# A change to a kernel

A Trainium2 kernel in raw Bass. Each change is traced through the code before it is run; then its result is given, and at the end why.

## The inputs

From the reference program:

~~~python
D_MODEL = 1024
BATCH = 1
SEQ = 1024
DEPTH = 1
N_MIXERS = 4
EPS = 1e-6
LN_EPS = 1e-5
CHUNK = 128
D_FF = 4 * D_MODEL
GM_WIDTH = 2 * D_MODEL
GM_GROUPS = 8
GM_GDIM = GM_WIDTH // GM_GROUPS
S5_WIDTH = D_MODEL
S5_GROUP = 16
S5_GROUPS = S5_WIDTH // S5_GROUP
S5_STATE = 64
S5_DT_MIN = 1e-3
S5_DT_MAX = 1e-1
RET_HEADS = max(4, D_MODEL // 256)
RET_DK = D_MODEL // RET_HEADS
RET_DV = 2 * RET_DK
RET_QD = RET_HEADS * RET_DK
RET_VD = RET_HEADS * RET_DV
ROPE_BASE = 10000.0
SC_WIDTH = D_MODEL
CONV_WIDTH = 3
kernel_name = "interleaved_hybrid_gmlp_s5_retnet_shortconv"
~~~

The reference program's inputs, by name, type and shape:

~~~text
x: float32 [1, 1024, 1024]
norm1_g: float32 [1, 1024]
norm2_g: float32 [1, 1024]
mlp_w1: float32 [1, 1024, 4096]
mlp_w2: float32 [1, 4096, 1024]
final_g: float32 [1024]
a_w_in: float32 [1, 1024, 4096]
a_ln_g: float32 [1, 2048]
a_ws: float32 [1, 8, 128, 128]
a_bs: float32 [1, 8, 128]
a_w_out: float32 [1, 2048, 1024]
b_w_in: float32 [0, 1024, 1024]
b_log_dt: float32 [0, 64]
b_a_re: float32 [0, 64, 64]
b_a_im: float32 [0, 64, 64]
b_b_re: float32 [0, 64, 64, 16]
b_b_im: float32 [0, 64, 64, 16]
b_c_re: float32 [0, 64, 16, 64]
b_c_im: float32 [0, 64, 16, 64]
b_d: float32 [0, 1024]
b_w_glu: float32 [0, 1024, 2048]
c_w_in: float32 [0, 1024, 6144]
c_gn_g: float32 [0, 2048]
c_w_out: float32 [0, 2048, 1024]
d_w_in: float32 [0, 1024, 3072]
d_conv_w: float32 [0, 3, 1, 1024]
d_w_out: float32 [0, 1024, 1024]
~~~

## The kernel

This version passes the check below. Parts that the changes do not touch are left out, as marked.

~~~python
from contextlib import ExitStack
import concourse.bass as bass
from concourse import mybir
F32 = mybir.dt.float32
F32R = mybir.dt.float32r
ALU = mybir.AluOpType
ACT = mybir.ActivationFunctionType
P = 128
T = 1024
D = 1024
W = 2 * D
F = 4 * D
GROUPS = 8
NB = 512
# ... lines 15 to 18 left out
QT = NB // P
# ... lines 20 to 28 left out
STEPPED = {0: [], 4: ["a11", "a12", "s2", "a22"]}
REGIONS = ["a11", "a12", "a22", "s2", "s3", "s4", "s1"]
# ... lines 31 to 41 left out
def unit_double(d, pos, k):
    return (112 if d == 0 else 280 + 56 * (d - 1)) + 8 * pos + k
# ... lines 44 to 65 left out
def trunk(nc, x, norm1_g, norm2_g, mlp_w1, mlp_w2, final_g, a_w_in, a_ln_g, a_ws, a_bs, a_w_out, out):
# ... lines 67 to 73 left out
    with ExitStack() as ctx:
        def at(name, shape, offset, dt=F32):
            return nc.alloc_sbuf_tensor_at(name, shape, dt, offset=offset)
        def sem(name):
            return ctx.enter_context(nc.semaphore(name))
        BASE = 4224
        REGION = 16384
        HALF = 8192
# ... lines 82 to 86 left out
        def region(name):
            return BASE + REGION * REGIONS.index(name)
        high = {s: at(f"{s}_high", [P, QT, NB], region(s), F32R) for s in REGIONS}
        low = {s: at(f"{s}_low", [P, QT, NB], region(s) + HALF, F32R) for s in REGIONS}
        raw_a11 = at("raw_a11", [P, QT, NB], region("s3"))
        raw_a21 = at("raw_a21", [P, QT, NB], region("s3") + HALF)
        raw_s3 = at("raw_s3", [P, QT, NB], region("s3") + HALF)
        raw_a12 = at("raw_a12", [P, QT, NB], region("s4"))
        raw_s2 = at("raw_s2", [P, QT, NB], region("s4") + HALF)
        raw_s4 = at("raw_s4", [P, QT, NB], region("s4") + HALF)
        raw_s1 = at("raw_s1", [P, QT, NB], region("s1") + HALF)
        raw_a22 = at("raw_a22", [P, QT, NB], region("a22") + HALF)
        raw_of = {"a12": raw_a12, "s2": raw_s2, "s1": raw_s1, "s3": raw_s3, "s4": raw_s4, "a22": raw_a22}
        quad_a11 = at("quad_a11", [P, 4 * QT, P], region("a11"))
        quad_a21 = at("quad_a21", [P, 4 * QT, P], region("a22") + HALF)
        quad_a12 = at("quad_a12", [P, 4 * QT, P], region("s2"))
        quad_a22 = at("quad_a22", [P, 4 * QT, P], region("s2") + HALF)
        junk = at("junk", [P, 4, NB], region("s1"))
        junk_low = at("junk_low", [P, 4, NB], region("a22"))
        memory = at("left_and_right", [P, (r_at - BASE) // 2048, NB], BASE)
        def view(offset, blocks):
            first = (offset - BASE) // 2048
            return memory[:, first:first + blocks, :]
        quarter = [view(q_at + HALF * i, QT) for i in range(4)]
        pair_b11 = view(region("s2"), 2 * QT)
        pair_b12 = view(region("s3"), 2 * QT)
        pair_b22 = view(region("s4"), 2 * QT)
        pair_t2 = view(region("s1"), 2 * QT)
        left3 = view(region("a22"), QT)
        rows = at("rows", [P, MT, D], r_at)
        block_of = {"c11": rows[:, 0:4, 0:NB], "c12": rows[:, 0:4, NB:], "c21": rows[:, 4:8, 0:NB],
                    "c22": rows[:, 4:8, NB:]}
        ring_high = [at(f"ring_high{e}", [P, NB], ring_at + 4096 * e, F32R) for e in range(4)]
# ... lines 120 to 126 left out
        gain_rows = at("gain_rows", [JT, P], v0_at + 4096 + 4 * P)
        ws_t = at("ws_t", [P, GROUPS, P], small_at)
        final_b = at("final_b", [P, D], small_at)
        bias = at("bias", [P, GROUPS, P], small_at + 4096)
        scratch = at("scratch", [P, 2, NB], small_at + HALF)
        tiny_at = [small_at + HALF + 4096]
        def tiny(name, shape):
            size = 4
            for s in shape[1:]:
                size *= s
            t = at(name, shape, tiny_at[0])
            tiny_at[0] += (size + 31) // 32 * 32
            return t
# ... lines 140 to 145 stand in the diff
        neg_g1 = tiny("neg_g1", [P, KT])
        x_sq = tiny("x_sq", [P, 2, MT])
        x_ms = tiny("x_ms", [P, MT])
        x_rms = tiny("x_rms", [P, MT])
        x_rstd = tiny("x_rstd", [P, MT])
        ln_stats = tiny("ln_stats", [P, MT, 4, 6])
        ln_mv = tiny("ln_mv", [P, MT, 2])
        ln_ve = tiny("ln_ve", [P, MT])
        ln_std = tiny("ln_std", [P, MT])
        ln_rstd = tiny("ln_rstd", [P, MT])
        ln_shift = tiny("ln_shift", [P, MT])
        y_sq = tiny("y_sq", [P, 2, MT])
# ... lines 158 to 193 left out
        x_landed = {b: sem(f"x_landed_{b}") for b in ("a11_left", "a11_right", "a12", "a21", "a22")}
# ... lines 195 to 204 left out
        final_landed = sem("final_landed")
        g2_landed = sem("g2_landed")
# ... lines 207 to 213 stand in the diff
        out_stored = sem("out_stored")
        last_stored = sem("last_stored")
# ... lines 216 to 219 left out
        low_done = sem("low_done")
        combo_high = sem("combo_high")
        combo_low = sem("combo_low")
        combo_sum = sem("combo_sum")
# ... lines 224 to 268 left out
        def left_index(d, half):
            b = left_buffer(d, half)
            if b == 2:
                return (region("a22") - BASE) // 2048
            return (q_at - BASE) // 2048 + 4 * ((0 if d == 0 else 2) + b)
        def right_index(pos):
            place = {0: "s2", 1: "s2", 2: "s1", 3: "s4", 4: "s3", 5: "s2", 6: "s1"}[pos]
            return (region(place) - BASE) // 2048
# ... lines 277 to 280 left out
        def pair_of(d, pos, k):
            i = left_index(d, 2 * pos + k // 4) + k % 4
            j = right_index(pos) + k
# ... lines 284 to 289 stand in the diff
            eng.wait_ge(drained[bank], fill[what, bank] + 1)
        def y_final(eng, blk):
            for bank in set_of(slot_double(0, Y_FINAL[blk])):
                emptied(eng, ("double", 0, Y_FINAL[blk]), bank)
        def combo_count(n, s, k=3):
            if n == 0:
                return 4 if s == "a11" else 4 + COMBOS.index(s) + 1
            before = ["a11"] + COMBOS
# ... lines 298 to 304 stand in the diff
        @block.tensor
        def _(pe):
# ... lines 307 to 321 left out
            def single_unit(n, pos, k):
# ... lines 323 to 330 left out
                pe.wait_ge(low_done, unit(n, pos, k) + 1)
# ... lines 332 to 345 left out
            def double_unit(d, pos, k):
                pe.wait_ge(low_done, unit_double(d, pos, k) + 1)
                e = (k + 2) % 4
                left, right = (0, 1) if left_first(d, pos, k) else (1, 0)
# ... lines 350 to 357 left out
            def last_units():
                for m in range(4):
                    bank = set_of(slot_double(2, 6))[m]
                    c = slice(m * P, (m + 1) * P)
                    for k in range(4, 8):
                        if m == 0:
                            pe.wait_ge(low_done, unit_double(2, 6, k) + 1)
                        e = pair_entry(2, 6, k)
                        left, right = (0, 1) if left_first(2, 6, k) else (1, 0)
# ... lines 367 to 461 left out
        def _(sp):
            counts = {}
            def load(key, dst, src, signal, name):
                counts[name] = counts.get(name, 0) + 16
                landed[key] = (signal, counts[name])
                sp.dma_start(dst, src).then_inc(signal, 16)
# ... lines 468 to 476 left out
            def load_left(d, half):
# ... lines 478 to 481 left out
                dst = left3 if b == 2 else quarter[(0 if d == 0 else 2) + b]
# ... lines 483 to 486 left out
            def left_freed(d, half):
                if half >= 3:
                    old = half - 3
                    sp.wait_ge(low_done, unit_double(d, old // 2, 4 * (old % 2) + 3) + 1)
                elif d == 2:
                    old = half + 11
                    sp.wait_ge(low_done, unit_double(1, old // 2, 4 * (old % 2) + 3) + 1)
# ... lines 494 to 496 left out
                else:
                    n = 3 if d == 0 else 7
                    sp.wait_ge(low_done, unit(n, 4 + half, 3) + 1)
            def store_sum(n, s, src):
                sp.dma_start(sums_of(n, s), src).then_inc(sum_stored[s], 16)
# ... lines 502 to 509 left out
            def store_block(n, blk):
                block_ready(n, blk)
                if kind(n) == "v":
                    sp.dma_start(v_of(n, blk), block_of[blk]).then_inc(v_stored[blk], 16)
                else:
                    store_sum(n, {"c11": "a11", "c22": "a22", "c12": "a12"}[blk], block_of[blk])
            def store_s(n, i):
                s, src = [("s3", spare[:, :, :]), ("s1", block_of["c21"]), ("s2", block_of["c22"]),
# ... lines 518 to 533 left out
            def single(n):
# ... lines 535 to 541 left out
                if kind(n) == "u":
                    if prev in SUMMED:
                        sp.wait_ge(sum_stored["s3"], 16 * (SUMMED.index(prev) + 1))
# ... lines 545 to 547 left out
                if kind(n) == "u":
                    if prev in SUMMED:
                        sp.wait_ge(sum_stored["s1"], stored("s1", prev))
# ... lines 551 to 554 left out
                sp.wait_ge(low_done, unit(n, 3, 3) + 1)
# ... lines 556 to 575 left out
                if n not in (3, 7):
                    sp.wait_ge(low_done, unit(n, 4, 3) + 1)
# ... lines 578 to 580 left out
                    sp.wait_ge(low_done, unit(n, 5, 3) + 1)
# ... lines 582 to 592 left out
                if n not in (3, 7):
                    sp.wait_ge(low_done, unit(n, 6, 3) + 1)
# ... lines 595 to 604 left out
            def load_rows(d, blk):
                load(("rows", d, blk), block_of[blk],
                     {"c11": x_v[:, 0:4, 0:NB], "c12": x_v[:, 0:4, NB:], "c21": x_v[:, 4:8, 0:NB],
                      "c22": x_v[:, 4:8, NB:]}[blk] if d == 0 else y_of(blk), rows_landed[blk], f"rows_{blk}")
            def load_quads(b, blk, dst):
# ... lines 610 to 622 stand in the diff
                    load_left(d, half)
                if d < 2:
# ... lines 625 to 627 left out
                    left(2)
                    if d == 0:
                        left(4)
                    store_s(n, 0)
                    sp.wait_ge(sum_stored["a11"], last)
                    if d == 1:
                        sp.wait_ge(y_stored["c11"], 16)
# ... lines 635 to 639 left out
                    if d == 0:
# ... lines 641 to 644 left out
                        sp.wait_ge(low_done, unit_double(0, 1, 7) + 1)
# ... lines 646 to 670 left out
                if d > 0:
                    sp.wait_ge(low_done, unit_double(d, 1, 7) + 1)
# ... lines 673 to 676 left out
                if d == 0:
                    sp.wait_ge(t_summed, t_sum(3, 3))
                    load_weight(4, "b11")
                    sp.wait_ge(low_done, unit(3, 6, 3) + 1)
# ... lines 681 to 684 left out
                if d == 1:
                    sp.wait_ge(low_done, unit_double(1, 3, 7) + 1)
# ... lines 687 to 690 left out
                if d == 1:
                    sp.wait_ge(low_done, unit_double(1, 4, 7) + 1)
                    load_pair(2, "b12")
                if d == 0:
                    y_final(sp, "c12")
                    sp.dma_start(y_of("c12"), block_of["c12"]).then_inc(y_stored["c12"], 16)
# ... lines 697 to 699 left out
                left(12)
                if d == 1:
                    sp.wait_ge(low_done, unit_double(1, 5, 7) + 1)
# ... lines 703 to 705 left out
                left(13)
# ... lines 707 to 709 left out
                if d == 0:
                    y_final(sp, "c22")
# ... lines 712 to 724 stand in the diff
            load_x("a11_left", 0, 0, NB // 2)
            sp.dma_start(quarter[0][:, 0:1, :], weight(0, "b11")[:, 0:1, :]).then_inc(first_landed, 16)
            load_x("a11_right", 0, NB // 2, NB // 2)
            load(("b11", 0), quarter[0][:, 1:4, :], weight(0, "b11")[:, 1:4, :], quarter_landed[0], "quarter0")
            load_x("a12", 0, NB, NB)
            load_weight(0, "b12")
            load_x("a21", 4, 0, NB)
            load_x("a22", 4, NB, NB)
# ... lines 733 to 739 left out
            sp.dma_start(g2_fours[:, :, :], norm2_g.rearrange("a (h p j) -> p (a h) j", h=2, j=4)).then_inc(g2_landed, 16)
# ... lines 741 to 756 left out
        def _(act):
# ... lines 758 to 765 left out
            def split_high(n, pos, k):
# ... lines 767 to 773 left out
                if n == 4 and pos == 0 and k < 2:
                    act.wait_ge(unit_begun, done(unit_double(0, 6, 6)))
# ... lines 776 to 784 left out
            def split_pair_high(d, pos, k):
# ... lines 786 to 790 left out
                else:
                    act.wait_ge(*landed["left", d, 2 * pos + h])
# ... lines 793 to 804 left out
                elif (d, pos, k) == (2, 6, 7):
                    act.wait_ge(low_done, unit_double(2, 4, 7) + 1)
# ... lines 807 to 818 left out
            def evict_turned(blk, banks, steps=range(4)):
                dst = {"a11": raw_a11, "a12": raw_a12, "a21": raw_a21, "a22": raw_a22}[blk]
                kb = int(blk[2]) - 1
                for k in steps:
                    f = 4 * kb + k
                    filled(act, ("turn", 0, blk), banks[k])
                    if blk == "a11":
                        act.wait_ge(combo_low, k + 1)
                    nc.scalar.activation(dst[:, k, :], ps[:, banks[k], :], ACT.Copy, scale=g1[:, f:f + 1])\
                      .then_inc(drained[banks[k]], 1)
            def first_high(k):
# ... lines 830 to 851 stand in the diff
                if s in ("a12", "a22"):
                    for bank in set_of(1):
                        emptied(act, ("turn", 0, s), bank)
                elif s in STEPPED[n]:
                    for k in range(4):
# ... lines 857 to 866 stand in the diff
            def snap(n, i):
                pos, blk = [(0, "c11"), (2, "c12"), (3, "c22")][i]
# ... lines 869 to 872 left out
                elif n == 4:
                    act.wait_ge(y_stored[blk], 16)
                elif n > 2:
                    act.wait_ge(s_summed, s_sum(n - 1, 0))
                    act.wait_ge(sum_stored[["a11", "s4", "s2"][i]], stored(["a11", "s4", "s2"][i], n - 1))
# ... lines 878 to 889 left out
            def activate(n, blk):
                banks = chain_set(n)
                if blk == "c21":
# ... lines 893 to 897 left out
                    elif n > 4:
                        act.wait_ge(sum_stored["s1"], stored("s1", n - 1))
                if kind(n) == "v":
                    act.wait_ge(x_inverted, 1)
                    for m in range(4):
                        src = finished(n, blk, m)
# ... lines 904 to 916 left out
                for m in range(4):
                    src = finished(n, blk, m)
                    nc.scalar.activation(block_of[blk][:, m, :], src, ACT.Relu)\
                      .then_inc(drained[banks[m]] if blk == "c21" else relued, 1)
                for m in range(4):
# ... lines 922 to 925 left out
                    nc.scalar.activation(block_of[blk][:, m, :], block_of[blk][:, m, :], ACT.Square).then_inc(acted, 1)
            def normalise(n, blk):
# ... lines 928 to 931 left out
                for m in range(4):
                    c = slice(4 * tb + m, 4 * tb + m + 1)
                    nc.scalar.activation(held[:, m, :], held[:, m, :], ACT.Identity, bias=ln_shift[:, c],
                                         scale=ln_rstd[:, c]).then_inc(normed, 1)
            def square_rows(d, blk, sums, signal, steps=range(4)):
                tb, fb = int(blk[1]) - 1, int(blk[2]) - 1
                pos = Y_FINAL[blk]
                if blk == "c12":
                    act.wait_ge(sum_stored["s3"], 32 if d == 0 else 16 * len(SUMMED))
# ... lines 941 to 944 left out
            def single(n):
                if n == 0:
                    evict_turned("a12", set_of(1))
                    high_combo(0, "a12")
# ... lines 949 to 951 left out
                    evict_turned("a22", set_of(1))
# ... lines 953 to 955 left out
                    snap(0, 0)
# ... lines 957 to 962 stand in the diff
                    split_high(4, 1, 3)
                else:
# ... lines 965 to 968 left out
                    else:
                        activate(n - 1, "c21")
                        split_high(n, 1, 0)
                    for k in range(1, 4):
                        split_high(n, 1, k)
                if n in (0, 4):
                    high_combo(n, "s2")
                split_high(n, 2, 0)
                split_high(n, 2, 1)
                if n == 0:
                    square_x((0, 1, 2, 3), NB, D)
                else:
                    snap(n, 0)
# ... lines 982 to 987 left out
                if n in (0, 4):
                    high_combo(n, "s1")
                split_high(n, 3, 1)
                if n == 0:
                    high_combo(0, "s3")
# ... lines 993 to 1044 left out
            def double(d):
                for pos in range(7):
# ... lines 1047 to 1053 left out
                    if pos == 6 and d == 2:
                        square_rows(2, "c11", o_sq, o_squared, (0, 1))
                    split_pair_high(d, pos, 5)
                    if pos == 6 and d == 2:
                        square_rows(2, "c11", o_sq, o_squared, (2, 3))
                        act.wait_ge(o_step, 2)
                        nc.scalar.activation(o_rms[:, 0:4], o_ms[:, :], ACT.Sqrt).then_inc(o_rooted, 1)
# ... lines 1061 to 1074 stand in the diff
                    for k in range(4):
                        if pos < 6 or d == 1:
                            split_pair_high(d, pos + 1, k)
                        elif d == 0:
# ... lines 1079 to 1081 left out
            def square_x(steps, first, end):
                for m in steps:
                    if (m, first) in ((0, NB), (4, 0)):
                        act.wait_ge(x_landed["a12" if m == 0 else "a21"], 16)
                    if m == 4:
                        act.wait_ge(x_landed["a22"], 16)
# ... lines 1088 to 1123 left out
            for i, m in enumerate((4, 5, 6, 7)):
                square_rows(2, "c21", o_sq, o_squared, [i])
                act.wait_ge(o_squared, 9 + m)
                nc.scalar.activation(o_rms[:, m:m + 1], o_sq[:, 0, m:m + 1], ACT.Sqrt, bias=o_ms_a[:, m:m + 1],
                                     scale=1.0 / D).then_inc(o_rooted, 1)
# ... lines 1129 to 1132 left out
        def _(dve):
# ... lines 1134 to 1154 left out
                    nc.vector.tensor_tensor(block_of["c21"][:, m, :], ps[:, bank, :], scale_b[:, 1, :], ALU.mult)\
# ... lines 1156 to 1158 left out
            def split_low(n, pos, k):
                if pos == 7:
                    n, pos = n + 1, 0
                dve.wait_ge(high_done, unit(n, pos, k) + 1)
                nc.vector.tensor_tensor(ring_low[k][:, :], right_place(n, pos)[:, k, :],
                                        ring_high[k][:, :].bitcast(F32), ALU.subtract).then_inc(low_done, 1)
            def split_pair_low(d, pos, k):
# ... lines 1166 to 1168 left out
                dve.wait_ge(high_done, unit_double(d, pos, k) + 1)
                nc.vector.tensor_tensor(pair_low[e][:, :, :], pair_of(d, pos, k), pair_high[e][:, :, :].bitcast(F32),
                                        ALU.subtract).then_inc(low_done, 1)
# ... lines 1172 to 1176 left out
            def sum_t(n, i):
                q = {b: quarter[i][:, :, :] for b, i in places(n).items()}
                if i == 0:
                    dve.wait_ge(*landed["b12", n])
                    dve.wait_ge(low_done, unit(n, 0, 3) + 1)
                    args = q["b11"], q["b12"], q["b11"]
                elif i == 1:
                    dve.wait_ge(*landed["b22", n])
                    dve.wait_ge(t_summed, t_sum(n, 0))
                    dve.wait_ge(low_done, unit(n, 1, 3) + 1)
# ... lines 1187 to 1190 left out
                else:
                    dve.wait_ge(*landed["b21 again", n])
                    dve.wait_ge(low_done, unit(n, 2, 3) + 1)
                    args = q["b21"], q["b11"], q["b21"]
                nc.vector.tensor_tensor(*args, ALU.subtract).then_inc(t_summed, 1)
            def sum_t_double(d, i, h):
                c = slice(4 * h, 4 * h + 4)
                if i == 0:
                    dve.wait_ge(*landed["b11", d, h])
                    dve.wait_ge(*landed["b12", d, h])
                    dve.wait_ge(low_done, unit_double(d, 0, 4 * h + 3) + 1)
# ... lines 1202 to 1209 left out
                else:
                    dve.wait_ge(*landed["b21", d, h])
                    dve.wait_ge(low_done, unit_double(d, 2, 4 * h + 3) + 1)
                    args = pair_t2[:, c], pair_b11[:, c], pair_t2[:, c]
                nc.vector.tensor_tensor(*args, ALU.subtract).then_inc(t_summed, 1)
            def first_low(k):
                dve.wait_ge(combo_high, k + 1)
                nc.vector.scalar_tensor_tensor(out=low["a11"][:, k, :], in0=ps[:, 4 + k, :], scalar=g1[:, k:k + 1],
                                               in1=high["a11"][:, k, :].bitcast(F32), op0=ALU.mult, op1=ALU.subtract)\
                  .then_inc(combo_low, 1)
            def low_a11(n, k):
                dve.wait_ge(combo_high, (10 if n == 4 else 0) + k + 1)
                nc.vector.tensor_tensor(low["a11"][:, k, :], raw_a11[:, k, :], high["a11"][:, k, :].bitcast(F32),
                                        ALU.subtract).then_inc(combo_low, 1)
            def low_turned(s):
                for k in range(4):
                    dve.wait_ge(combo_high, combo_count(4, s, k))
                    nc.vector.scalar_tensor_tensor(out=low[s][:, k, :], in0=raw_of[s][:, k, :],
                                                   scalar=g2_fours[:, 0, k:k + 1],
                                                   in1=high[s][:, k, :].bitcast(F32), op0=ALU.mult, op1=ALU.subtract)\
                      .then_inc(combo_low, 1)
            def low_step(n, s, k):
                dve.wait_ge(combo_high, combo_count(n, s, k))
                nc.vector.tensor_tensor(low[s][:, k, :], raw_of[s][:, k, :], high[s][:, k, :].bitcast(F32),
                                        ALU.subtract).then_inc(combo_low, 1)
            def low_combo(n, s):
# ... lines 1236 to 1248 stand in the diff
                        for bank in set_of(1):
                            emptied(dve, ("turn", 0, blk), bank)
                    args = raw_s2[:, :, :], raw_a22[:, :, :], raw_s3[:, :, :], ALU.subtract
                elif s == "s1":
                    dve.wait_ge(combo_sum, combo_sum_count(n, "s2"))
                    args = raw_s1[:, :, :], raw_s2[:, :, :], raw_a11[:, :, :], ALU.add
                else:
# ... lines 1256 to 1273 stand in the diff
                if blk in ("c12", "c22") and kind(n) == "u":
                    dve.wait_ge(p5_added, n - 1)
                for m in range(4):
# ... lines 1277 to 1279 left out
                    nc.vector.tensor_tensor(block_of[blk][:, m, :], ps[:, bank, :], block_of[blk][:, m, :], ALU.add)\
                      .then_inc(drained[bank], 1)
            ADD_TO = ["c11", "c22", "c12", "c12", "c22", "c11", "c21"]
            def add_rows(d, pos, steps=range(4)):
# ... lines 1284 to 1290 left out
                for m in steps:
# ... lines 1292 to 1296 left out
                    if d == 0:
                        nc.vector.tensor_tensor(piece, ps[:, bank, :], piece, ALU.add).then_inc(drained[bank], 1)
                    else:
                        nc.vector.scalar_tensor_tensor(
                            out=piece, in0=ps[:, bank, :], scalar=y_r2[:, 4 * tb + m:4 * tb + m + 1], in1=piece,
                            op0=ALU.mult, op1=ALU.add).then_inc(drained[bank], 1)
# ... lines 1303 to 1325 left out
            def gate_product(n, blk, m):
# ... lines 1327 to 1333 left out
                nc.vector.tensor_tensor(block_of[blk][:, m, :], scratch[:, j % 2, :], block_of[blk][:, m, :],
                                        ALU.mult).then_inc(gated, 1)
# ... lines 1336 to 1344 left out
            def sum_s(n, i):
                last = SUMMED.index(n)
                c = block_of
                if i == 0:
# ... lines 1349 to 1352 left out
                    if last:
                        dve.wait_ge(sum_stored["s3"], 16 * last)
                    args = spare[:, :, :], c["c11"], c["c21"], ALU.subtract
                elif i == 1 and n == 3:
                    dve.wait_ge(gated, block_piece(1, "c21", 3))
                    dve.wait_ge(low_done, unit_double(0, 0, 3) + 1)
# ... lines 1359 to 1361 left out
                elif i == 2 and n == 3:
                    dve.wait_ge(low_done, unit_double(0, 1, 3) + 1)
                    dve.wait_ge(s_summed, s_sum(n, 0))
                    args = left3[:, :, :], c["c22"], spare[:, :, :], ALU.subtract
                elif i == 2:
                    dve.wait_ge(sum_stored["a22"], 16 * (last + 1))
                    dve.wait_ge(s_summed, s_sum(n, 0))
                    args = c["c22"], c["c22"], spare[:, :, :], ALU.subtract
                else:
                    dve.wait_ge(sum_stored["a12"], 16 * (last + 1))
                    dve.wait_ge(s_summed, s_sum(n, 2))
                    s2 = left3[:, :, :] if n == 3 else c["c22"]
                    args = c["c12"], c["c12"], s2, ALU.subtract
                nc.vector.tensor_tensor(*args).then_inc(s_summed, 1)
            def single(n):
                prev = n - 1 if n not in (0, 4) else -1
                summed = prev in SUMMED
                if n == 0:
                    sum_t(0, 0)
                    low_combo(0, "a12")
# ... lines 1382 to 1385 left out
                    sum_combo(0, "s2")
                    split_low(0, 1, 2)
# ... lines 1388 to 1396 stand in the diff
                    split_low(n, 1, 1)
                    if kind(prev) == "u":
                        gate(prev, "c21")
                    split_low(n, 1, 2)
                    split_low(n, 1, 3)
                sum_t(n, 1)
# ... lines 1403 to 1417 stand in the diff
                    sum_combo(0, "s1")
                if summed:
                    sum_s(prev, 1)
                split_low(n, 2, 2)
                if n == 4:
                    low_step(4, "s2", 3)
                    sum_combo(4, "s1")
# ... lines 1425 to 1429 left out
                if n == 2:
# ... lines 1431 to 1435 left out
                    nc.vector.tensor_scalar(ln_ve[:, :], ln_mv[:, :, 1], LN_EPS, None, ALU.add).then_inc(ln_step, 1)
# ... lines 1437 to 1439 left out
                    nc.vector.scalar_tensor_tensor(out=ln_shift[:, :], in0=ln_mv[:, :, 0], scalar=-1.0,
                                                   in1=ln_rstd[:, :], op0=ALU.mult, op1=ALU.mult).then_inc(ln_step, 1)
# ... lines 1442 to 1448 left out
                if n == 0:
                    low_combo(0, "s3")
# ... lines 1451 to 1454 left out
                    nc.vector.tensor_tensor(x_ms[:, :], x_sq[:, 0, :], x_sq[:, 1, :], ALU.add).then_inc(x_summed, 1)
                    dve.wait_ge(x_rooted, 1)
                    nc.vector.reciprocal(x_rstd[:, :], x_rms[:, :]).then_inc(x_inverted, 1)
                if summed:
                    sum_s(prev, 3)
# ... lines 1460 to 1465 stand in the diff
                    for i in range(2):
                        bank = other_set(1)[2 + i]
# ... lines 1468 to 1540 left out
            def double(d):
# ... lines 1542 to 1579 left out
                for pos in range(1, 7):
                    if d == 1 and pos == 1:
                        dve.wait_ge(y_squared, 16)
                        nc.vector.tensor_scalar(y_ms_a[:, :], y_sq[:, 1, :], 1.0 / D, EPS, ALU.mult, ALU.add)\
                          .then_inc(y_step, 1)
                        dve.wait_ge(y_step, 1)
                        nc.vector.scalar_tensor_tensor(out=y_ms[:, :], in0=y_sq[:, 0, :], scalar=1.0 / D,
                                                       in1=y_ms_a[:, :], op0=ALU.mult, op1=ALU.add).then_inc(y_step, 1)
# ... lines 1588 to 1590 left out
                    late = d == 0 and pos < 3
                    if not late:
# ... lines 1593 to 1598 stand in the diff
                            if k in (5, 6):
                                sum_t_double(0, 1, k - 5)
                        elif k < 6 and pos in (1, 2, 4):
# ... lines 1602 to 1609 stand in the diff
                              .then_inc(o_step, 1)
                            dve.wait_ge(final_landed, 16)
                            finish_first()
# ... lines 1613 to 1620 stand in the diff
                            split_pair_low(d, pos + 1, k)
                            if (d, pos, k) == (0, 1, 1):
# ... lines 1623 to 1625 left out
                        elif d == 0:
                            split_low(3, 7, k)
            def finish_first():
                dve.wait_ge(o_squared, 12)
                dve.wait_ge(o_step, 1)
                nc.vector.scalar_tensor_tensor(out=o_ms[:, :], in0=o_sq[:, 0, 0:4], scalar=1.0 / D,
                                               in1=o_ms_a[:, 0:4], op0=ALU.mult, op1=ALU.add).then_inc(o_step, 1)
# ... lines 1633 to 1636 left out
            def finish_a(m):
                nc.vector.scalar_tensor_tensor(out=rows[:, m, 0:NB], in0=rows[:, m, 0:NB], scalar=o_rstd[:, m:m + 1],
                                               in1=final_b[:, 0:NB], op0=ALU.mult, op1=ALU.mult).then_inc(o_done, 1)
            filled(dve, "g1", 7)
            nc.vector.tensor_scalar(neg_g1[:, :], ps[:, 7, 0:KT], -1.0, None, ALU.mult).then_inc(gains_negated, 1)
# ... lines 1642 to 1670 left out
        def _(pool):
# ... lines 1672 to 1675 left out
            nc.gpsimd.memset(eps[:, :], EPS).then_inc(eps_set, 1)
            nc.gpsimd.memset(x_sq[:, 1, 4:MT], 0.0).then_inc(squares_cleared, 1)
# ... lines 1678 to 1686 stand in the diff
                nc.gpsimd.tensor_tensor(rows[:, m, NB:], rows[:, m, NB:], final_b[:, NB:], ALU.mult)\
                  .then_inc(o_multiplied, 1)
# ... lines 1689 to 1704 left out
~~~

## The check

Each version is built for the chip and then run in the instruction-level simulator with its race detector on. The run must end, and the outputs must be finite and agree with the reference within bounds. A version can fail by a data race, a semaphore race, a deadlock, NaN or inf, wrong values, a read of memory that it has not written, or a refusal by the build. The simulator fills memory that was never written with NaN and refuses most reads of bytes that still belong to an earlier tile.

## Change 1, to the kernel above

~~~diff
--- before.py
+++ after.py
@@ -140,6 +140,7 @@
         ident = tiny("ident", [P, P])
         gains = tiny("gains", [P, KT + JT])
         g2_fours = tiny("g2_fours", [P, 2, QT])
+        neg_g2 = tiny("neg_g2", [P, QT])
         g1, ln_g = gains[:, 0:KT], gains[:, KT:]
         table_load = tiny("table_load", [P, 1])
         eps = tiny("eps", [P, 1])
@@ -207,7 +208,7 @@
         quads_landed = {b: sem(f"quads_landed_{b}") for b in ("a11", "a21", "a12", "a22")}
         y_turned = sem("y_turned")
         y_scaled = sem("y_scaled")
-        s3_pooled = sem("s3_pooled")
+        g2_negated = sem("g2_negated")
         v_stored = {b: sem(f"v_stored_{b}") for b in BLOCKS}
         y_stored = {b: sem(f"y_stored_{b}") for b in BLOCKS}
         sum_stored = {s: sem(f"sum_stored_{s}") for s in REGIONS}
@@ -284,6 +285,11 @@
             i, j = min(i, j), max(i, j)
             return memory[:, i:j + 1:j - i, :]
         Y_FINAL = {"c12": 3, "c22": 4, "c11": 5, "c21": 6}
+        def move_quads(eng, b, blk, dst, quadrants):
+            for q in quadrants:
+                for r in range(4):
+                    eng.dma_start(dst[32 * q:32 * q + 32, r:4 * QT:4, :],
+                                  block_of[blk][32 * r:32 * r + 32, :, P * q:P * q + P]).then_inc(quads_landed[b], 16)
         def filled(eng, what, bank):
             eng.wait_ge(full[bank], fill[what, bank] + 1)
         def emptied(eng, what, bank):
@@ -298,7 +304,7 @@
             before = sum(4 if b in STEPPED[n] else 1 for b in before[:before.index(s)])
             return 10 + before + (k if s in STEPPED[n] else 0) + 1
         def combo_sum_count(n, s, k=3):
-            return {"s2": 1, "s1": 2, "s4": 3}[s] if n == 0 else {"s2": 3 + k + 1, "s1": 8, "s4": 8 + k + 1}[s]
+            return {"s2": 1, "s1": 2, "s4": 3}[s] if n == 0 else                 {"s3": 3 + k + 1, "s2": 7 + k + 1, "s1": 12, "s4": 12 + k + 1}[s]
         def u_scaled_count(n, blk):
             return 3 * (n - 2) + BLOCKS.index(blk) + 1
         block = ctx.enter_context(nc.Block())
@@ -610,13 +616,6 @@
                 sp.wait_ge(y_stored[blk], 16)
                 for q in range(4):
                     sp.dma_start(dst[32 * q:32 * q + 32, :, :], y_quadrant(blk, q)).then_inc(quads_landed[b], 16)
-            def move_quads(b, blk, dst):
-                y_final(sp, blk)
-                for q in range(4):
-                    for r in range(4):
-                        sp.dma_start(dst[32 * q:32 * q + 32, r:4 * QT:4, :],
-                                     block_of[blk][32 * r:32 * r + 32, :, P * q:P * q + P])\
-                          .then_inc(quads_landed[b], 16)
             def double(d):
                 def left(half):
                     left_freed(d, half)
@@ -712,13 +711,15 @@
                     sp.dma_start(y_of("c22"), block_of["c22"]).then_inc(y_stored["c22"], 16)
                     load_quads("a21", "c22", quad_a21)
                     sp.wait_ge(low_done, unit_double(0, 5, 7) + 1)
-                    move_quads("a12", "c11", quad_a12)
+                    y_final(sp, "c11")
+                    move_quads(sp, "a12", "c11", quad_a12, range(4))
                     sp.dma_start(y_of("c11"), block_of["c11"]).then_inc(y_stored["c11"], 16)
                     sp.wait_ge(low_done, unit_double(0, 6, 3) + 1)
                     load_weight(4, "b12")
                     sp.wait_ge(low_done, unit_double(0, 6, 7) + 1)
                     load_weight(4, "b22")
-                    move_quads("a22", "c21", quad_a22)
+                    y_final(sp, "c21")
+                    move_quads(sp, "a22", "c21", quad_a22, (0, 1))
                     sp.dma_start(y_of("c21"), block_of["c21"]).then_inc(y_stored["c21"], 16)
             def load_x(blk, t, f, width):
                 sp.dma_start(rows[:, t:t + 4, f:f + width], x_v[:, t:t + 4, f:f + width]).then_inc(x_landed[blk], 16)
@@ -830,22 +831,21 @@
                 filled(act, ("turn", 0, "a11"), 4 + k)
                 nc.scalar.activation(high["a11"][:, k, :], ps[:, 4 + k, :], ACT.Copy, scale=g1[:, k:k + 1])\
                   .then_inc(combo_high, 1)
-            def scale_y(blk):
-                i, raw = {"a11": (0, raw_a11), "a21": (1, raw_a21)}[blk]
+            def scale_a11():
                 act.wait_ge(g2_landed, 16)
-                act.wait_ge(y_turned, i + 1)
                 for k in range(4):
-                    nc.scalar.activation(raw[:, k, :], raw[:, k, :], ACT.Copy,
-                                         scale=g2_fours[:, 2 - int(blk[2]), k:k + 1]).then_inc(y_scaled, 1)
+                    act.wait_ge(y_turned, k + 1)
+                    nc.scalar.activation(raw_a11[:, k, :], raw_a11[:, k, :], ACT.Copy,
+                                         scale=g2_fours[:, 1, k:k + 1]).then_inc(y_scaled, 1)
             def high_a11():
                 for k in range(4):
                     act.wait_ge(y_scaled, k + 1)
                     nc.scalar.activation(high["a11"][:, k, :], raw_a11[:, k, :], ACT.Copy).then_inc(combo_high, 1)
             def high_turned(s):
-                act.wait_ge(y_turned, {"a12": 3, "a22": 4}[s])
                 if s == "a12":
                     act.wait_ge(unit_begun, done(unit_double(0, 6, 5)))
                 for k in range(4):
+                    act.wait_ge(y_turned, {"a12": 8, "a22": 12}[s] + k + 1)
                     nc.scalar.activation(high[s][:, k, :], raw_of[s][:, k, :], ACT.Copy,
                                          scale=g2_fours[:, 0, k:k + 1]).then_inc(combo_high, 1)
             def high_combo(n, s):
@@ -857,10 +857,8 @@
                         act.wait_ge(combo_sum, combo_sum_count(n, s, k))
                         nc.scalar.activation(high[s][:, k, :], raw_of[s][:, k, :], ACT.Copy).then_inc(combo_high, 1)
                     return
-                elif (n, s) == (4, "s3"):
-                    act.wait_ge(s3_pooled, 1)
-                else:
-                    act.wait_ge(combo_sum, combo_sum_count(n, "s1" if s == "s3" else s))
+                else:
+                    act.wait_ge(combo_sum, combo_sum_count(n, "s1" if (n, s) == (0, "s3") else s))
                 if (n, s) == (0, "s1"):
                     act.wait_ge(x_squared, 8)
                 nc.scalar.activation(high[s][:, :, :], raw_of[s][:, :, :], ACT.Copy).then_inc(combo_high, 1)
@@ -957,6 +955,9 @@
                 elif n == 4:
                     high_turned("a12")
                     split_high(4, 1, 0)
+                    y_final(act, "c21")
+                    act.wait_ge(low_done, unit_double(0, 5, 7) + 1)
+                    move_quads(act, "a22", "c21", quad_a22, (2, 3))
                     split_high(4, 1, 1)
                     square_rows(0, "c21", y_sq, y_squared)
                     split_high(4, 1, 2)
@@ -1061,14 +1062,12 @@
                     if pos == 4 and d != 1:
                         square_rows(d, "c12", y_sq if d == 0 else o_sq, y_squared if d == 0 else o_squared)
                     if pos == 5 and d == 0:
-                        scale_y("a11")
+                        scale_a11()
                     split_pair_high(d, pos, 6)
                     if pos == 5 and d == 0:
                         high_a11()
                     if pos == 5 and d != 1:
                         square_rows(d, "c22", y_sq if d == 0 else o_sq, y_squared if d == 0 else o_squared)
-                    if pos == 6 and d == 0:
-                        scale_y("a21")
                     split_pair_high(d, pos, 7)
                     if pos == 6 and d == 0:
                         square_rows(0, "c11", y_sq, y_squared)
@@ -1236,13 +1235,13 @@
                 dve.wait_ge(combo_high, combo_count(n, s))
                 nc.vector.tensor_tensor(low[s][:, :, :], raw_of[s][:, :, :], high[s][:, :, :].bitcast(F32),
                                         ALU.subtract).then_inc(combo_low, 1)
-            def turn_y(blk):
+            def turn_y(blk, steps=range(4)):
                 src, dst = {"a11": (quad_a11, raw_a11), "a21": (quad_a21, raw_a21), "a12": (quad_a12, raw_a12),
                             "a22": (quad_a22, raw_a22)}[blk]
                 dve.wait_ge(quads_landed[blk], 64 if blk in ("a11", "a21") else 256)
                 dve.wait_ge(low_done, unit_double(0, 3 if blk == "a12" else 4, 7) + 1)
-                nc.vector.transpose(dst[:, :, :].rearrange("p j t -> p (j t)"),
-                                    src[:, :, :].rearrange("p t (i j) -> p j t i", j=4)).then_inc(y_turned, 1)
+                for j in steps:
+                    nc.vector.transpose(dst[:, j, :], src[:, :, j:P:4]).then_inc(y_turned, 1)
             def sum_combo(n, s):
                 if s == "s2":
                     for blk in ("a22", "a21"):
@@ -1256,18 +1255,22 @@
                     dve.wait_ge(combo_sum, combo_sum_count(n, "s1"))
                     args = raw_s4[:, :, :], raw_a12[:, :, :], raw_s2[:, :, :], ALU.subtract
                 nc.vector.tensor_tensor(*args).then_inc(combo_sum, 1)
-            def sum_turned(s):
-                if s == "s2":
-                    dve.wait_ge(y_turned, 4)
-                    dve.wait_ge(s3_pooled, 1)
-                    out, left, right = raw_s2, raw_a22, raw_s3
-                else:
-                    dve.wait_ge(combo_sum, combo_sum_count(4, "s1"))
-                    out, left, right = raw_s4, raw_a12, raw_s2
-                for k in range(4):
-                    nc.vector.scalar_tensor_tensor(out=out[:, k, :], in0=left[:, k, :], scalar=g2_fours[:, 0, k:k + 1],
-                                                   in1=right[:, k, :], op0=ALU.mult, op1=ALU.subtract)\
-                      .then_inc(combo_sum, 1)
+            def sum_turned(s, steps=range(4)):
+                for k in steps:
+                    if s == "s3":
+                        dve.wait_ge(y_turned, 4 + k + 1)
+                        dve.wait_ge(y_scaled, k + 1)
+                        dve.wait_ge(g2_negated, 1)
+                        out, left, gain, right, op = raw_s3, raw_a21, neg_g2, raw_a11, ALU.add
+                    elif s == "s2":
+                        dve.wait_ge(y_turned, 12 + k + 1)
+                        dve.wait_ge(combo_sum, combo_sum_count(4, "s3", k))
+                        out, left, gain, right, op = raw_s2, raw_a22, g2_fours[:, 0, :], raw_s3, ALU.subtract
+                    else:
+                        dve.wait_ge(combo_sum, combo_sum_count(4, "s1"))
+                        out, left, gain, right, op = raw_s4, raw_a12, g2_fours[:, 0, :], raw_s2, ALU.subtract
+                    nc.vector.scalar_tensor_tensor(out=out[:, k, :], in0=left[:, k, :], scalar=gain[:, k:k + 1],
+                                                   in1=right[:, k, :], op0=ALU.mult, op1=op).then_inc(combo_sum, 1)
             def add_block(n, blk):
                 pos = {"c11": 1, "c22": 4, "c12": 5}[blk]
                 kept = {"c11": 0, "c22": 3, "c12": 2}[blk]
@@ -1388,9 +1391,14 @@
                     split_low(0, 1, 3)
                 elif n == 4:
                     low_turned("a12")
+                    split_low(4, 1, 0)
                     sum_t(4, 0)
-                    for k in range(4):
-                        split_low(4, 1, k)
+                    split_low(4, 1, 1)
+                    for k in range(2):
+                        turn_y("a22", [k])
+                        sum_turned("s2", [k])
+                    split_low(4, 1, 2)
+                    split_low(4, 1, 3)
                 else:
                     split_low(n, 1, 0)
                     sum_t(n, 0)
@@ -1403,15 +1411,18 @@
                 if n == 0:
                     low_combo(0, "s2")
                 if n == 4:
-                    turn_y("a22")
-                    sum_turned("s2")
                     low_step(4, "s2", 0)
                 split_low(n, 2, 0)
                 if n == 4:
+                    turn_y("a22", [2])
+                    sum_turned("s2", [2])
                     low_step(4, "s2", 1)
                 if summed:
                     sum_s(prev, 0)
                 split_low(n, 2, 1)
+                if n == 4:
+                    turn_y("a22", [3])
+                    sum_turned("s2", [3])
                 if n == 4:
                     low_step(4, "s2", 2)
                 if n == 0:
@@ -1460,6 +1471,9 @@
                 if n > 0:
                     split_low(n, 3, 2)
                 if n == 1:
+                    dve.wait_ge(g2_landed, 16)
+                    nc.vector.tensor_scalar(neg_g2[:, :], g2_fours[:, 1, :], -1.0, None, ALU.mult)\
+                      .then_inc(g2_negated, 1)
                     bank = other_set(1)[1]
                     filled(dve, "gains", bank)
                     nc.vector.tensor_copy(ln_g, ps[:, bank, 0:JT]).then_inc(drained[bank], 1)
@@ -1593,6 +1607,8 @@
                         add_rows(d, pos - 1)
                     if d == 0 and pos == 5:
                         turn_y("a11")
+                    if d == 0 and pos == 6:
+                        turn_y("a21")
                     for k in range(4, 8):
                         split_pair_low(d, pos, k)
                         if d == 0 and pos == 1:
@@ -1602,8 +1618,8 @@
                             sum_t_double(d, {1: 1, 2: 2, 4: 3}[pos], k - 4)
                         if d == 0 and pos == 6:
                             low_a11(4, k - 4)
-                        if d == 0 and pos == 6 and k == 5:
-                            turn_y("a21")
+                        if d == 0 and pos == 6 and k in (5, 6):
+                            sum_turned("s3", [2 * k - 10, 2 * k - 9])
                         if d == 2 and pos == 6 and k == 5:
                             dve.wait_ge(o_squared, 8)
                             nc.vector.tensor_scalar(o_ms_a[:, :], o_sq[:, 1, :], 1.0 / D, EPS, ALU.mult, ALU.add)\
@@ -1613,8 +1629,10 @@
                     if late:
                         add_rows(d, pos - 1)
                     if pos == 6 and d == 0:
-                        turn_y("a12")
+                        turn_y("a12", [0, 1, 2])
                     for k in range(4):
+                        if pos == 6 and d == 0 and k == 1:
+                            turn_y("a12", [3])
                         if pos == 6 and d == 0 and k == 2:
                             add_rows(0, 6)
                         if pos < 6 or d == 1:
@@ -1678,9 +1696,6 @@
             pool.wait_ge(ws_landed, 16)
             nc.gpsimd.affine_select(out=ws_nat[:, :, :], in_=ws_nat[:, :, :], compare_op=ALU.is_ge, fill=0.0, base=0,
                                     pattern=[[0, GROUPS], [-1, P]], channel_multiplier=1).then_inc(ws_masked, 1)
-            pool.wait_ge(y_scaled, 8)
-            nc.gpsimd.tensor_tensor(raw_s3[:, :, :], raw_a11[:, :, :], raw_a21[:, :, :], ALU.subtract)\
-              .then_inc(s3_pooled, 1)
             pool.wait_ge(final_landed, 16)
             for m in range(MT):
                 pool.wait_ge(o_squared, m + 1)
~~~

### Trace

1. Hunks in order.
- `neg_g2` [P,4] is a new tiny tile (32 bytes), and the later tiny tiles shift.
- `s3_pooled` is replaced by `g2_negated`.
- `move_quads` becomes shared, with an engine and a quadrant list.
- `combo_sum_count` gains four s3 values for n=4.
- SP moves quadrants 0 and 1 of a22 and ACT moves 2 and 3, both on `quads_landed["a22"]`.
- `scale_a11` replaces `scale_y`; `high_turned` waits per step on `y_turned`.
- `high_combo(4,"s3")` waits on `combo_sum`.
- `turn_y` becomes four transposes per block, one increment each.
- `sum_turned` gains an s3 case with `neg_g2`.
- `single(4)` on DVE interleaves a22 turns, s2 sums and s2 low steps.
- `neg_g2` is computed at n=1.
- DVE `double(0)` turns a21 at pos 6 before the splits, sums s3 at k=5 and 6, and splits the a12 turn.
- The Pool subtraction is removed.

2. `neg_g2`: is it written before it is read? DVE writes it in `single(1)` after `dve.wait_ge(g2_landed, 16)` and increments `g2_negated`. `sum_turned("s3")` in `double(0)` waits `g2_negated` 1. The order closes. The growth is 32 bytes. `scalar=gain[:, k:k + 1]` is a legal [P,1] fp32 operand.

3. `combo_sum` at n=4. Phase 0 leaves 3. The s3 steps give 4, 5, 6, 7; s2 gives 8, 9, 10, 11; s1 gives 12; s4 gives 13 to 16. The formula returns 3+k+1, 7+k+1, 12 and 12+k+1. They agree, and the DVE order s3, s2, s1, s4 holds in the printed lines. `high_combo(4,"s3")` takes k=3, so 7, which is all four s3 steps.

4. `y_turned`: a11 gives 1..4, a21 5..8, a12 9..12, a22 13..16. `scale_a11` waits k+1. The s3 sum waits 4+k+1. `high_turned("a12")` waits 8+k+1 and a22 waits 12+k+1. The s2 sum waits 12+k+1. All match. `y_scaled` now ends at 4. Pool's wait for 8 went with its subtraction, so no wait for 8 is left in the printed lines.

5. s3 value: `neg_g2*raw_a21 + raw_a11`, with raw_a11 already scaled by `g2_fours[:,1]`. This equals scaled a11 minus scaled a21, as before. `raw_s3` and `raw_a21` share bytes at region s3 + HALF, and step k reads and writes the same block k, so the in-place use is elementwise. At k=5 the steps are [0,1]; at k=6 they are [2,3].

6. Quads a22: SP issues 2x4 DMAs for 128 and ACT 2x4 for 128. `turn_y` waits 256, the full total, so no partial value is consumed. Could ACT write region s2 + HALF too early? `pair_b11` covers that region and is read at pos 5; ACT waits `low_done` for unit_double(0,5,7). It reads c21 after `y_final(act, "c21")`. Both are guarded.

7. Does the ACT wait deadlock? `y_final` needs `add_rows(0, 6)`, which DVE reaches at k=2 of the last inner loop. Before it DVE needs `split_low(3,7,0..1)`, fed by ACT's (4,0,k) splits, which stand earlier on ACT. `high_turned("a12")` needs `y_turned` 12, which DVE gives at k=1. DVE's `split_low(4,1,0)` needs the ACT split placed before the moves, and its first a22 turn comes after `split_low(4,1,1)`. No cycle shows.

8. Lifetime of the turn sources. `quad_a22` is [P,16,128] fp32 at `region("s2") + HALF`: 8192 bytes. `low["s2"]` is [P,4,512] at `region(s) + HALF` with s = s2: the same 8192 bytes. Block k of `low["s2"]` (2048 bytes) is `quad_a22[:, 4k:4k+4, :]`.
In the old order `turn_y("a22")` read all of quad_a22 before `low_step(4, "s2", 0)`. What does each new transpose read? `src[:, :, j:P:4]` takes all 16 t and every fourth column from j. Each of the four steps therefore spans every block of the region; the split is not by block.

9. DVE order in `single(4)` by hand:
- `turn_y("a22",[0])`, s2 sum 0; `turn_y("a22",[1])`, s2 sum 1. Quad intact.
- `split_low(4,1,2)`, `split_low(4,1,3)`, `sum_t(4,1)`.
- `low_step(4,"s2",0)` writes `low["s2"][:,0,:]`, which is `quad_a22[:, 0:4, :]`, all 128 columns.
- `split_low(4,2,0)`.
- `turn_y("a22",[2])` reads `quad_a22[:, 0:16, 2:128:4]`, including t=0..3, already overwritten.
- s2 sum 2, then `low_step(4,"s2",1)` overwrites t=4..7.
- `split_low(4,2,1)`, then `turn_y("a22",[3])` reads columns 3::4 with t=0..7 overwritten.
So raw_a22 block 2 gets low-part residue for 4 of 16 t groups and block 3 for 8 of 16. That feeds both the a22 and s2 operands of n=4. The damage is certain if the queue runs in order.

10. Is the new write-then-read ordered by a wait? `low_step` increments `combo_low`. `turn_y("a22",[2])` waits only `quads_landed["a22"]` at 256 and `low_done` at unit_double(0,4,7)+1, both met long before. `split_low(4,2,0)` between them waits `high_done`, set by ACT's split; no printed ACT line on that path waits for this `combo_low`, though some split_high lines are left out. The Trainium skill's VectorE page says the DRAIN does not make a same-engine read-after-write safe. The kernel itself waits on DVE's own semaphores for such pairs, for instance `dve.wait_ge(y_step, 1)` before reading `y_ms_a`. The read of bytes written by `low_step` thus has no DVE wait on `combo_low` before it, and the same holds for step 3 against `low_step(4,"s2",1)`.

11. Converse pair: `low_step(4,"s2",0)` after turns 0 and 1 is covered, since the s2 sums wait `y_turned` 13 and 14. `quad_a12` against `high["s2"]` is also safe: all four a12 turns are counted at 12 before ACT passes `high_turned("a12")`.

12. Weighing. The counts, the DMA split and the s3 move hold. The fault is the interleaving of a22 turns with s2 low steps over shared bytes. It has two faces: DVE reads back bytes of another DVE write with no wait on `combo_low` between, which the race detector meets during the run, and the values are wrong even when executed in order. The detector comes ahead of the output comparison, so a data race is forecast first, with wrong values as the alternative if same-queue pairs are taken as ordered.

Verdict before the run: it fails with a data race (chance of passing: 4 in 100).

### Result

The version deadlocked.

~~~text
DeadlockException: Deadlock detected!
simulate(): machine quiescent with 16 timeline(s) still parked — deadlock:
  Core 0: DVE waits for ACT, ACT waits for DVE.
  Core 0: DVE is stuck at I-9766 (TensorTensor, kernel.py:1162): high
~~~

## Trying a fix

The message parks DVE at line 1162, the `ring_low` subtraction of `split_low`; its cut word "high" is likely `high_done`. In `single(4)` ACT runs `high_combo(4, "s2")` before `split_high(4, 2, 0)`. Its steps wait for `combo_sum` 8, 9, 10 and 11. DVE gives 8 and 9, but the change put `sum_turned("s2", [2])` after `split_low(n, 2, 0)` and step 3 after `split_low(n, 2, 1)`. ACT parks at 10 while DVE needs ACT's split, a cycle that step 7 missed. The repair must supply all four s2 sums before `split_low(n, 2, 0)`. Putting them also before `low_step(4, "s2", 0)` cures the overwrite of `quad_a22` that steps 8 to 10 found, since sum 3 waits for `y_turned` 16. Moving only ACT's steps would leave that overwrite.

~~~diff
--- before.py
+++ after.py
@@ -1412,16 +1412,14 @@
                     low_combo(0, "s2")
                 if n == 4:
+                    for k in (2, 3):
+                        turn_y("a22", [k])
+                        sum_turned("s2", [k])
                     low_step(4, "s2", 0)
                 split_low(n, 2, 0)
                 if n == 4:
-                    turn_y("a22", [2])
-                    sum_turned("s2", [2])
                     low_step(4, "s2", 1)
                 if summed:
                     sum_s(prev, 0)
                 split_low(n, 2, 1)
-                if n == 4:
-                    turn_y("a22", [3])
-                    sum_turned("s2", [3])
                 if n == 4:
                     low_step(4, "s2", 2)
~~~

DVE now reaches `combo_sum` 11 without needing any pos 2 split, so ACT can finish `high_combo(4, "s2")` and then split. Every read of `quad_a22` completes before `low["s2"]` is written. Counts, their order and the space total stay the same. The remaining risk is a race that the deadlock hid, in what stands behind the parked instructions, whose guards partly stand in left-out lines. The printed waits cover them, so a pass is likely. Chance of passing: 85 in 100.

The patched version passed the check.

The pass confirms that the cycle is gone; the patched version was not run on a chip. The run does not prove that the overwrite of `quad_a22` would have failed, because no run tested it alone. The patch cures both by order. For the deadlock alone the text above was too strict in saying that the repair must supply all four s2 sums before `split_low(n, 2, 0)`: ACT's s2 steps 2 and 3 could instead have followed `split_high(4, 2, 0)` and `split_high(4, 2, 1)`, which would leave the overwrite. It gives up the overlap of a22 turns and s2 sums 2 and 3 with the pos 2 splits; turns 0 and 1 stay between the pos 1 splits.

## Why change 1 failed

The rule that decides is in-order issue: the Trainium skill's PSUM page calls the ScalarE and VectorE queues strict FIFO, so an instruction behind an unmet wait cannot supply what the other engine needs. Before the change, the whole of `sum_turned("s2")` stood ahead of `split_low(n, 2, 0)`, so ACT's loop could finish first. A chip would hang too, since these are real semaphore waits.

The trace in hindsight. Step 7 concluded "No cycle shows" after following DVE only to its first a22 turn. It never set ACT's `high_combo(4, "s2")` loop beside step 9's own DVE list. Step 3 had already given the formula for the targets, so writing the ACT order next to that list would have shown the third target out of reach before the run.

Step 12 ranked the overlap first, and step 9 called its damage certain if the queue runs in order. Yet `turn_y("a22", [2])` stands behind the parked split and is never reached, so neither that race nor its wrong values could come first. The overlap is real in the printed addresses, but no run reached it, so whether the detector would object to that same-engine pair stays open. The patched version keeps the shared bytes and finishes all four a22 turns before the first `low_step(4, "s2", 0)`.

To carry over. When one engine's producer steps are spread between its splits, write the partner engine's waits beside them in queue order with their targets. Check that no partner loop demands a later step before the split that the producer needs first.
